# A change to a kernel

A Trainium2 kernel in raw Bass. Each change is traced through the code before it is run; then its result is given, and at the end why.

## The inputs

From the reference program:

~~~python
D_MODEL = 2048
BATCH = 1
SEQ = 256
DEPTH = 1
HEAD_DIM = 128
N_HEADS_DSA = 8
N_HEADS_MOBA = 8
KV_LATENT = 256
IDX_HEADS = 16
IDX_DIM = 64
DSA_TOPK_MAX = 256
MOBA_BLOCK = 256
MOBA_TOPK_MAX = 3
N_MEM = 256
N_HEADS_MEM = 4
D_FF = -(-8 * D_MODEL // (3 * 256)) * 256
ATTN_Q_BLOCK = 128
MOBA_Q_BLOCK = 64
DSA_WIDTH = N_HEADS_DSA * HEAD_DIM
MOBA_WIDTH = N_HEADS_MOBA * HEAD_DIM
MEM_WIDTH = N_HEADS_MEM * HEAD_DIM
SPLIT_SIZES = (DSA_WIDTH, KV_LATENT, IDX_HEADS * IDX_DIM, IDX_DIM, IDX_HEADS,
               MOBA_WIDTH, MOBA_WIDTH, MOBA_WIDTH, D_MODEL, D_MODEL)
IN_WIDTH = sum(SPLIT_SIZES)
ALPHA = (2.0 * DEPTH) ** 0.25
BETA = (8.0 * DEPTH) ** -0.25
LN_EPS = 1e-5
CHUNK = 64
Q_BLOCK = 128
N_HEADS = 4
BRANCH_W = N_HEADS * HEAD_DIM
N_BRANCH = 3
LEFT_CHUNKS = 8
BAND = (LEFT_CHUNKS + 1) * CHUNK
MAX_REL = 128
N_REL = 2 * MAX_REL + 1
QKVG_COLS = N_BRANCH * 4 * BRANCH_W
IN_COLS = QKVG_COLS + N_HEADS + N_BRANCH * D_MODEL
EPS = 1e-6
NEG = -1e30
def setup_inputs(seed=0):
    out = dict(first_inputs(seed))
    for name, value in second_inputs(seed + 1).items():
        if name != "x":
            out[name + "_2"] = value
    return out
def setup_inputs(seed=0):
    import zlib
    import numpy as np
    out = dict(_drawn_inputs(seed))
    spreads = {}
    factors = {'b_gate': 8.0,
     'kv_norm_g': 8.0,
     'idx_k_norm_g': 8.0,
     'idx_k_norm_b': 8.0,
     'norm_g_2': 7.067,
     'b_f_2': 64.0,
     'b_gate_2': 8.0,
     'qk_norm_g_2': 8.0}
    for name, (base, spread) in spreads.items():
        noise = np.random.default_rng([zlib.crc32(name.encode()), seed]).standard_normal(out[name].shape)
        drawn = base * np.exp(spread * noise) if base else spread * noise
        out[name] = __import__('jax').numpy.asarray(drawn.astype(out[name].dtype))
    for name, factor in factors.items():
        out[name] = (out[name] * factor).astype(out[name].dtype)
    return out
~~~

## The kernel

This version passes the check below. Parts that the changes do not touch are left out, as marked.

~~~python
from contextlib import ExitStack, contextmanager
import concourse.bass as bass
from concourse import mybir
F32 = mybir.dt.float32
F32R = mybir.dt.float32r
ACT = mybir.ActivationFunctionType
ALU = mybir.AluOpType
AX = mybir.AxisListType
ds = bass.ds
P = 128
S = 256
R = S // P
D = 2048
KT = D // P
HD = 128
NB = 512
GK = 2
SLOTS = 4
AHEAD = 2
H_DSA, H_MOBA, H_MEM, H_B2 = 8, 8, 4, 4
# ... lines 21 to 23 left out
BR_W = H_B2 * HD
# ... lines 25 to 27 left out
SCALE = HD ** -0.5
# ... lines 29 to 35 left out
C_LAT = C_QDSA + H_DSA * HD
# ... lines 37 to 39 left out
C_VM = C_QM + 2 * H_MOBA * HD
C_GA = C_VM + H_MOBA * HD
# ... lines 42 to 52 left out
TOKENS = {
    "pe": ("s_done", "t_done", "x_done", "o_done"),
    "act": ("x_ready", "pt_ready", "idx_read"),
    "dve": ("s_read", "o_free", "relu_used"),
# ... lines 57 to 59 left out
        self.engine, self.per, self.local, self.loop_at = engine, per, {}, None
        self.base = {name: 1 for names in TOKENS.values() for name in names}
    def value(self, name, back=0):
        fixed = self.base.get(name, 0) + self.local.get(name, 0) - back
        if self.loop_at is None:
            return fixed
        i, key = self.loop_at
        step = self.per.get((key, name), 0)
        assert fixed > 0 or step == 0 or self.per.get("counting"), (key, name, fixed)
        return fixed + i * step if step else fixed
    def next(self, name, n=1):
        self.local[name] = self.local.get(name, 0) + n
        return self.value(name)
# ... lines 73 to 94 left out
def two_blocks(nc, a, out, per):
    ctx = ExitStack()
    with ctx:
        def sb(name, shape, dt=F32):
            return ctx.enter_context(nc.sbuf_tensor("b_" + name, shape, dt))
        sems = {}
        def sem(name):
            if name not in sems:
                sems[name] = ctx.enter_context(nc.semaphore("s_" + name))
            return sems[name]
# ... lines 105 to 111 left out
        ident = sb("ident", [P, P])
# ... lines 113 to 116 left out
        nat = sb("nat", [P, R, NB])
        logits = sb("logits", [P, 2, NB])
        probs_t = sb("probs_t", [P, NB])
        aux_a = sb("aux_a", [P, NB])
        aux_b = sb("aux_b", [P, NB])
        q_st = sb("q_st", [P, S])
        v_st = sb("v_st", [P, R, HD])
# ... lines 124 to 126 left out
        logf = sb("logf", [P, R, H_B2])
        f_a = sb("f_a", [P, R, H_B2])
        f_b = sb("f_b", [P, R, H_B2])
        c_q = sb("c_q", [P, R, H_B2])
        stats = sb("stats", [P, R, 4, 6])
        mv = sb("mv", [P, R, 2])
        sd = sb("sd", [P, R * 4])
        rstd = sb("rstd", [P, R * 4])
# ... lines 135 to 140 stand in the diff
            with ExitStack() as own:
                return [own.enter_context(nc.sbuf_tensor("b_" + n, s, t)) for n, s, t in shapes]
        (qi_st, relu_s, score, lat_nat, lat_t, kidx2, kidx_t, w_uk_st, w_uv_st, bias_d, bias_m, w_idx, kv_g,
         ik_g, ik_b) = shared(
            ("qi_st", [P, 2, S], F32),
            ("relu_s", [P, CW], F32),
            ("score", [P, CW], F32),
            ("lat_nat", [P, R, LAT], F32),
# ... lines 149 to 152 left out
            ("w_uv_st", [P, 2, HD], F32),
# ... lines 154 to 168 left out
        (qkm_t, vm, qi_t, qd_t, oh, ol, gate_a) = shared(
            ("qkm_t", [P, 2 * H_MOBA, S], F32), ("vm", [P, R, H_MOBA * HD], F32),
# ... lines 171 to 174 left out
        (mem_nat, mem_hi, mem_lo, kmem_t, vmem) = shared(
            ("mem_nat", [P, R, D], F32), ("mem_hi", [P, KT, S], F32R), ("mem_lo", [P, KT, S], F32R),
            ("kmem_t", [P, H_MEM, S], F32), ("vmem", [P, R, H_MEM * HD], F32))
        (qmem_t, om_h, om_l) = shared(
            ("qmem_t", [P, H_MEM, S], F32), ("om_h", [P, H_MEM, S], F32R), ("om_l", [P, H_MEM, S], F32R))
        (ff_h, ff_l) = shared(("ff_h", [P, 4 * 4, S], F32R), ("ff_l", [P, 4 * 4, S], F32R))
        (q2_t, k2_t, v2, s2_t, y_h, y_l, gate2, merged2) = shared(
            ("q2_t", [P, H_B2, S], F32), ("k2_t", [P, H_B2, S], F32), ("v2", [P, R, BR_W], F32),
            ("s2_t", [P, H_B2, S], F32), ("y_h", [P, H_B2, S], F32R), ("y_l", [P, H_B2, S], F32R),
            ("gate2", [P, R, D], F32), ("merged2", [P, R, D], F32))
# ... lines 185 to 190 stand in the diff
            return x.rearrange("p a n -> p (a n)")
        def width(g):
            return NB if not isinstance(g, int) or g >= KT // GK else FIRST_W
        @block.sync
        def _(sp):
            c = Counts("sp", per)
            def group(w, row, col, n=NB):
                slot = c.local.get("g", 0) + (c.base.get("g", 0))
# ... lines 199 to 202 left out
                for at, width_, to in ((col, n, 0),) if n == NB else ((C_LAT, LAT, 0), (C_KIDX, KIDX_W, LAT)):
                    src = w[row:row + GK * P, ds(at, width_)].rearrange("(t p) n -> p t n", p=P)
                    sp.dma_start(stage[:, slot, :, to:to + width_], src).then_inc(sem(f"landed{slot}"), 16)
# ... lines 206 to 258 left out
        def _(pool):
            c = Counts("pool", per)
            def load(dst, src, name, **how):
                pool.dma_start(dst, src, **how).then_inc(sem(name), 16)
            def rows(v):
                return v.partition_broadcast(P)
            pool.memset(ident[:, :], 0.0).then_inc(sem("pool_step"), 1)
            pool.wait_ge(sem("pool_step"), c.next("pool_step"))
            pool.affine_select(out=ident[:, :], in_=ident[:, :], compare_op=ALU.not_equal, fill=1.0,
                               base=0, pattern=[[-1, P]], channel_multiplier=1).then_inc(sem("ident"), 1)
# ... lines 269 to 320 left out
            with c.loop(pool, "dsa", H_DSA - 1) as i:
# ... lines 322 to 324 left out
                pool.wait_ge(sem("o_done"), c.next("o_done"))
                load(w_uv_st[:, :, :], a["w_uv"][ds((i + 1) * LAT, LAT), :].rearrange("(t p) n -> p t n", p=P),
                     "uv")
            def stage_heads(name, n, q_src, v_src):
                with c.loop(pool, name, n) as i:
                    pool.wait_ge(sem("s_done"), i + c.at(name + "s"))
                    pool.tensor_copy(q_st[:, :], flat(q_src[:, ds(i, 1), :])).then_inc(sem("q_staged"), 1)
                    pool.wait_ge(sem("o_done"), i + c.at(name + "o"))
                    pool.tensor_copy(v_st[:, :, :], v_src[:, :, ds(i * HD, HD)]).then_inc(sem("v_staged"), 1)
# ... lines 334 to 362 left out
            for m in range(3):
                pool.wait_ge(sem("norm_ready"), m + 1)
                for n in (2, 3):
# ... lines 366 to 371 left out
                    for r in range(R):
                        x = x_res[:, r, cols]
                        pool.wait_ge(sem("pool_step"), c.value("pool_step", 1))
                        pool.tensor_tensor(x, x, vec_a[:, cols], ALU.mult).then_inc(sem("pool_step"), 1)
# ... lines 376 to 388 left out
            for n in range(3):
# ... lines 390 to 395 left out
                if n == 0:
                    pool.wait_ge(sem("s_read"), c.at("forget"))
                    for h in range(H_B2):
                        for lo, hi in TILE_COLS:
                            src = bass.AP(tensor=ext.tensor, offset=ext.offset + h * (2 * S - 1) + P,
# ... lines 401 to 406 left out
        def _(pe):
            c = Counts("pe", per)
            mm, T = nc.tensor.matmul, nc.tensor.transpose
# ... lines 410 to 480 left out
            def scores(pairs):
                pe.wait_ge(sem("s_read"), c.value("s_read"))
# ... lines 483 to 488 left out
            def turn_probs():
                pe.wait_ge(sem("p_ready"), c.next("p_ready"))
                pe.wait_ge(sem("pt_ready"), c.value("pt_ready"))
                for j in range(3):
                    ins = T(ps[:, PT, j * P:(j + 1) * P], logits[:, 0, j * P:(j + 1) * P], ident[:, :])
                ins.then_inc(sem("t_done"), 1)
# ... lines 495 to 498 left out
            def outputs():
                pe.wait_ge(sem("pt_ready"), c.value("pt_ready"))
                pe.wait_ge(sem("o_free"), c.value("o_free"))
                pe.wait_ge(sem("v_staged"), c.next("v_staged"))
                weigh(OT, 0, v_st[:, 0, :], v_st[:, 1, :]).then_inc(sem("o_done"), 1)
# ... lines 504 to 506 left out
            pe.wait_ge(sem("ident"), 1)
# ... lines 508 to 518 left out
            T(ps[:, TP, S:S + P], kidx2[:, 0, :], ident[:, :]).then_inc(sem("tp_done"), 1)
            for r in range(R):
                for ct in range(2):
                    ins = T(ps[:, TP + 1, ct * S + r * P:ct * S + (r + 1) * P],
                            lat_nat[:, r, ct * P:(ct + 1) * P], ident[:, :])
# ... lines 524 to 528 left out
            with c.loop(pe, "qk_m", 4):
                pe.wait_ge(sem("qi_staged"), c.next("qi_staged"))
                def index_head(j):
# ... lines 532 to 536 left out
                    for t, (lo, hi) in enumerate(TILE_COLS):
                        ins = mm(ps[:, AUX, lo:hi], qi_st[half, n // 2, t * P:(t + 1) * P],
# ... lines 539 to 546 left out
            with c.loop(pe, "dsa", 4) as i:
                def query_latent(h):
                    pe.wait_ge(sem("uk"), c.next("uk", 16))
                    pe.wait_ge(sem("x_ready"), c.value("x_ready"))
                    for ct in range(2):
                        ins = mm(ps[:, AUX, ct * S:(ct + 1) * S], w_uk_st[:, ct * P:(ct + 1) * P],
# ... lines 553 to 555 left out
                def lat_scores():
                    pe.wait_ge(sem("x_ready"), c.value("x_ready"))
                    scores([(aux_a[:, ct * S:(ct + 1) * S], lambda n, ct=ct: lat_t[:, ct, 0:n])
                            for ct in range(2)])
                def lat_outputs():
                    pe.wait_ge(sem("pt_ready"), c.value("pt_ready"))
                    pe.wait_ge(sem("x_ready"), c.value("x_ready"))
                    for ct in range(2):
                        ins = weigh(AUX, ct * S, lat_nat[:, 0, ct * P:(ct + 1) * P],
# ... lines 565 to 567 left out
                def value_up():
                    pe.wait_ge(sem("uv"), c.next("uv", 16))
                    pe.wait_ge(sem("x_ready"), c.value("x_ready"))
                    pe.wait_ge(sem("o_free"), c.value("o_free"))
                    for ct in range(2):
                        ins = mm(ps[:, OT, 0:S], w_uv_st[:, ct, :], aux_b[:, ct * S:(ct + 1) * S],
                                 start=ct == 0, stop=ct == 1)
                    ins.then_inc(sem("o_done"), 1)
                    c.next("o_free")
# ... lines 577 to 596 left out
            pe.wait_ge(sem("o_free"), c.value("o_free"))
# ... lines 598 to 618 left out
            pe.wait_ge(sem("o_free"), c.value("o_free"))
# ... lines 620 to 625 left out
            with c.loop(pe, "w_out", 3):
                weights()
            pe.wait_ge(sem("mem"), 16)
            feed_weights(mem_nat, lambda t: None, hi=mem_hi, lo=mem_lo)
            turn(left)
            weights(hi=mem_hi, lo=mem_lo)
            feed_weights(x_res, normed(0))
            turn(left)
# ... lines 634 to 662 stand in the diff
            for b in range(4):
                weights(kts=4, hi=om_h, lo=om_l)
            def turn_last(j):
                if j == 0:
                    turn(left)
            for f0, nf in FFN_PARTS:
                if f0 == 0:
                    feed_weights(x_res, normed(1))
# ... lines 671 to 685 left out
            def forget_logits(j):
# ... lines 687 to 689 left out
                for kt in range(KT):
                    for x in (x_hi, x_lo):
                        ins = mm(ps[0:2 * H_B2, AUX, 0:S], wf2[:, kt, :], x[:, kt, :],
                                 start=kt == 0 and x is x_hi, stop=kt == KT - 1 and x is x_lo)
                ins.then_inc(sem("f_done"), 1)
            for n in range(3):
                def turn_at_3(j):
                    if j == 3:
                        turn(nat_ready)
                    if n == 0 and j == 4:
                        pe.wait_ge(sem("f_nat"), 1)
                        for r in range(R):
                            ins = T(ps[:, AUX, S + r * 8:S + (r + 1) * 8], f_t[:, r * P:(r + 1) * P],
                                    ident[0:2 * H_B2, 0:2 * H_B2])
# ... lines 704 to 707 left out
                def forget_at(j):
                    if n == 0 and j == 0:
                        pe.wait_ge(sem("logf_ready"), 1)
                        mm(ps[:, AUX, 0:4], upto[:, 0, 0:P], logf[:, 0, :], start=True, stop=True)
                        mm(ps[:, AUX, 4:8], upto[:, 0, P:S], logf[:, 0, :], start=True, stop=False)
                        mm(ps[:, AUX, 4:8], upto[:, 1, P:S], logf[:, 1, :], start=False, stop=True)\
                            .then_inc(sem("f_done"), 1)
                    if n == 0 and j % 2 == 1:
                        pe.wait_ge(sem("ck_in"), c.next("ck_in"))
                        for t in range(R):
                            ins = mm(ps[:, AUX, 0:S], ones[:, :], aux_a[:, t * S:(t + 1) * S],
# ... lines 719 to 733 left out
                with c.loop(pe, f"branch{n}", 4) as i:
# ... lines 735 to 742 left out
                    def stick(j):
                        if j == 0:
                            pe.wait_ge(sem("q_staged"), c.next("q_staged"))
                            pe.wait_ge(sem("s_read"), c.value("s_read"))
                            for t, (lo, hi) in enumerate(((0, S), (S, CW))):
                                ins = mm(ps[:, SC, lo:hi], q_st[:, t * P:(t + 1) * P],
                                         q2_t[:, ds(i, 1), t * P:S], start=True, stop=True)
                            ins.then_inc(sem("s_done"), 1)
                            c.next("s_read")
                        if j == 3:
                            pe.wait_ge(sem("p_ready"), c.next("p_ready"))
                            mm(ps[:, PT, 0:S], lower[:, :], aux_b[:, 0:S], start=True, stop=False)
                            mm(ps[:, PT, P:S], ones[:, :], aux_b[:, S:CW], start=False, stop=True)
                            mm(ps[:, PT, S:CW], lower[:, :], aux_b[:, S:CW], start=True, stop=True)\
                                .then_inc(sem("t_done"), 1)
                            c.next("pt_ready")
# ... lines 759 to 761 left out
                pe.wait_ge(sem("o_free"), c.value("o_free"))
# ... lines 763 to 772 left out
        def _(act):
# ... lines 774 to 801 left out
            def evac(dst, func=ACT.Copy, nat_free=True, scale=None):
                for r in range(R):
# ... lines 804 to 807 left out
                    act.activation(dst(r), ps[:, ACC + r, :], func, scale=by).then_inc(sem(f"tile_out{r}"), 1)
# ... lines 809 to 815 left out
            def hi_batch(dst, t, scale=None):
# ... lines 817 to 819 left out
                else:
                    for k in range(2):
                        ins = act.activation(dst[:, k, :], ps[:, TP + t % 2, k * S:(k + 1) * S], ACT.Identity,
                                             scale=scale[:, 2 * t + k:2 * t + k + 1])
# ... lines 824 to 839 left out
            def exps():
                act.wait_ge(sem("nmax"), c.next("nmax"))
                c.next("s_read")
                for t, (lo, hi) in enumerate(TILE_COLS):
                    ins = act.activation(logits[:, 0, lo:hi], logits[:, 0, lo:hi], ACT.Exp,
                                         bias=nmax[:, t:t + 1], accum_out=rsum[:, t:t + 1])
                ins.then_inc(sem("exp_done"), 1)
            def probs_out(used):
                act.wait_ge(sem("t_done"), c.next("t_done"))
                act.wait_ge(sem(used), c.value(used))
                act.activation(probs_t[:, 0:CW], ps[:, PT, 0:CW], ACT.Copy).then_inc(sem("pt_ready"), 1)
            def out_hi(dst):
                act.wait_ge(sem("o_done"), c.next("o_done"))
                act.activation(dst, ps[:, OT, 0:S], ACT.Copy).then_inc(sem("oh_done"), 1)
# ... lines 854 to 870 left out
            with c.loop(act, "qk_m", 4):
                def index_head(j):
                    if j % 2:
                        act.wait_ge(sem("idx_done"), c.next("idx_done"))
                        act.wait_ge(sem("relu_used"), c.value("relu_used"))
                        act.activation(relu_s[:, :], ps[:, AUX, 0:CW], ACT.Relu).then_inc(sem("idx_read"), 1)
# ... lines 877 to 884 left out
            with c.loop(act, "dsa", 4) as i:
                def aux_out(dst, used):
                    act.wait_ge(sem("x_done"), c.next("x_done"))
                    act.wait_ge(sem(used), c.value(used))
                    act.activation(dst[:, :], ps[:, AUX, :], ACT.Copy).then_inc(sem("x_ready"), 1)
                def dsa(j):
                    if j in (0, 2):
                        aux_out(aux_a, "s_done")
# ... lines 893 to 897 left out
                    elif j == 4:
                        aux_out(aux_b, "o_done")
                        c.next("s_done")
                        exps()
                    elif j == 5:
                        out_hi(flat(oh[:, ds(i * 2, 1), :]))
                    elif j == 6:
                        probs_out("x_done")
                    elif j == 7:
                        aux_out(aux_b, "o_done")
                        out_hi(flat(oh[:, ds(i * 2 + 1, 1), :]))
# ... lines 909 to 920 left out
            with c.loop(act, "moba", 4) as i:
                def moba(j):
                    if j in (0, 3):
                        if j == 3:
                            out_hi(flat(oh[:, ds(i * 2, 1), :]))
                        exps()
                    if j in (2, 5):
                        probs_out("o_done")
                    if j == 6:
                        out_hi(flat(oh[:, ds(i * 2 + 1, 1), :]))
# ... lines 931 to 940 left out
            c.next("tp_done", 2)
            def ln_root(j):
                if j == 0:
                    root(sd[:, 0:R])
            weights(hook=ln_root)
            evac(lambda r: vmem[:, r, :])
            feed_weights(x_hi)
            to_nat()
# ... lines 949 to 969 stand in the diff
            root(sd[:, 0:R])
            def hidden(feeding=False, hook=None):
                if feeding:
                    feed_weights(x_hi)
                else:
                    weights(hook=hook)
                evac(lambda r: silu_g[:, r, :], ACT.Silu, nat_free=False)
# ... lines 977 to 996 left out
            act.activation(wf2[:, :, 0:H_B2], wf[:, :, :], ACT.Copy).then_inc(sem("wf_hi"), 1)
            def squares(j):
# ... lines 999 to 1005 left out
                if n == 0:
                    act.wait_ge(sem("t_done"), c.value("t_done"))
                for r in range(R):
                    ins = act.activation(logits[:, r, :], x_res[:, r, n * NB:(n + 1) * NB], ACT.Square,
                                         accum_out=ssq[:, r * 4 + n:r * 4 + n + 1])
                    ins.then_inc(sem("squares"), 1)
                    act.wait_ge(sem("squares"), c.next("squares"))
            def log1p_exp(x, src, count):
                act.wait_ge(sem(count), c.next(count))
                act.activation(x, src, ACT.Abs).then_inc(sem("act_step"), 1)
                act.wait_ge(sem("act_step"), c.next("act_step"))
                act.activation(x, x, ACT.Exp, scale=-1.0).then_inc(sem("act_step"), 1)
                act.wait_ge(sem("act_step"), c.next("act_step"))
                act.activation(x, x, ACT.Ln, bias=1.0).then_inc(sem("ln_done"), 1)
            for n in range(3):
# ... lines 1021 to 1043 left out
                evac(lambda r: v2[:, r, :], ACT.Identity, nat_free=False, scale=rms)
                tiles = c.value("tile_out1")
                with c.loop(act, f"branch{n}", 4) as i:
                    def soft(j):
                        if j == 0:
                            exps()
                        if j == 3:
                            probs_out("o_done")
                    def stick(j):
                        if j == 0:
                            log1p_exp(aux_b[:, 0:CW], logits[:, 1, 0:CW], "s_read")
                        if j == 3:
                            c.next("t_done")
                            act.wait_ge(sem("nmax"), c.next("nmax"))
                            act.wait_ge(sem("o_done"), c.value("o_done"))
                            act.activation(probs_t[:, 0:CW], logits[:, 0, 0:CW], ACT.Exp)\
                               .then_inc(sem("pt_ready"), 1)
                    def both(j):
                        (soft if n < 2 else stick)(j)
                        if j == 5:
                            c.next("o_done")
                            act.wait_ge(sem("y_ready"), c.next("y_ready"))
                            act.activation(flat(y_h[:, ds(i, 1), :]), aux_a[:, 0:S], ACT.Copy)\
                               .then_inc(sem("oh_done"), 1)
# ... lines 1068 to 1083 left out
        def _(dve):
            c = Counts("dve", per)
            def split():
# ... lines 1087 to 1092 left out
                dve.tensor_tensor(w_lo[:, slot, :, 0:n], stage[:, slot, :, 0:n],
                                  w_hi[:, slot, :, 0:n].bitcast(F32), ALU.subtract).then_inc(sem("lo_done"), 1)
# ... lines 1095 to 1112 left out
            def heads_in(dst, scale=None):
                for t in range(2):
                    dve.wait_ge(sem("tp_done"), c.next("tp_done"))
                    src = ps[:, TP + t, :].rearrange("p (k s) -> p k s", k=2)
# ... lines 1117 to 1147 left out
            def inverse_root(x, n, mean, eps):
                dve.tensor_scalar(sd[:, 0:n], x, mean, eps, ALU.mult, ALU.add).then_inc(sem("var"), 1)
                dve.wait_ge(sem("root"), c.next("root"))
                dve.reciprocal(rstd[:, 0:n], sd[:, 0:n]).then_inc(sem("dve_step"), 1)
                dve.wait_ge(sem("dve_step"), c.next("dve_step"))
            def logits_in(bias, op=ALU.add):
                dve.wait_ge(sem("s_done"), c.next("s_done"))
                dve.wait_ge(sem("t_done"), c.value("t_done"))
                dve.scalar_tensor_tensor(out=logits[:, 0, 0:CW], in0=ps[:, SC, 0:CW], scalar=SCALE,
                                         in1=bias, op0=ALU.mult, op1=op).then_inc(sem("s_read"), 1)
                dve.wait_ge(sem("s_read"), c.next("s_read"))
                for t, (lo, hi) in enumerate(TILE_COLS):
                    ins = dve.tensor_reduce(nmax[:, t:t + 1], logits[:, 0, lo:hi], AX.X, ALU.max)
                ins.then_inc(sem("dve_step"), 1)
                dve.wait_ge(sem("dve_step"), c.next("dve_step"))
                dve.tensor_scalar(nmax[:, :], nmax[:, :], -1.0, None, ALU.mult).then_inc(sem("nmax"), 1)
            def normalise(tiles, x, ready=("exp_done",)):
                dve.wait_ge(sem(ready[0]), c.next(ready[0]))
                dve.reciprocal(rinv[:, :], rsum[:, :]).then_inc(sem("dve_step"), 1)
                dve.wait_ge(sem("dve_step"), c.next("dve_step"))
                for t, (lo, hi) in enumerate(tiles):
                    ins = dve.tensor_scalar(x[:, lo:hi], x[:, lo:hi], rinv[:, t:t + 1], None, ALU.mult)
                ins.then_inc(sem("p_ready"), 1)
# ... lines 1171 to 1173 left out
            def out_lo(hi, lo):
                dve.wait_ge(sem("oh_done"), c.next("oh_done"))
                c.next("o_done")
                dve.tensor_tensor(lo, ps[:, OT, 0:S], hi.bitcast(F32), ALU.subtract).then_inc(sem("o_free"), 1)
            def gates_in(gate, vec, i, by=None):
                for r in range(R):
                    tile_done(r)
                    out_, bias = gate[:, r, ds(i * NB, NB)], vec[:, ds(i * NB, NB)]
# ... lines 1182 to 1197 left out
            def residual(i, alpha, stat):
                cols = ds(i * NB, NB)
                for r in range(R):
                    tile_done(r)
                    x = x_res[:, r, cols]
                    dve.scalar_tensor_tensor(out=x, in0=x, scalar=alpha, in1=ps[:, ACC + r, :],
                                             op0=ALU.mult, op1=ALU.add).then_inc(sem(f"tile_out{r}"), 1)
# ... lines 1205 to 1207 left out
                        dve.bn_stats(flat(stats[:, r, ds(i, 1), :]), x_res[:, r, cols]).then_inc(sem("dve_step"), 1)
                        dve.wait_ge(sem("dve_step"), c.next("dve_step"))
            def centre(cols):
                for r in range(R):
                    x = x_res[:, r, cols]
                    dve.scalar_tensor_tensor(out=x, in0=x, scalar=mv[:, r, 0:1], in1=vec_a[:, cols],
                                             op0=ALU.subtract, op1=ALU.mult).then_inc(sem("dve_step"), 1)
# ... lines 1215 to 1218 left out
                    dve.wait_ge(sem("dve_step"), c.value("dve_step", 1 - r))
# ... lines 1220 to 1222 left out
            def norm_root(vecs):
                for r in range(R):
                    dve.bn_aggr(mv[:, r, :], flat(stats[:, r, :, :])).then_inc(sem("dve_step"), 1)
                    dve.wait_ge(sem("dve_step"), c.next("dve_step"))
# ... lines 1227 to 1231 left out
                dve.reciprocal(rstd[:, 0:R], sd[:, 0:R]).then_inc(sem("norm_ready"), 1)
# ... lines 1233 to 1252 left out
                dve.bn_stats(stats[:, r, 0, :], kidx2[:, r, 0:IDX_D]).then_inc(sem("dve_step"), 1)
                dve.wait_ge(sem("dve_step"), c.next("dve_step"))
                dve.bn_aggr(mv[:, r, :], stats[:, r, 0, :]).then_inc(sem("dve_step"), 1)
                dve.wait_ge(sem("dve_step"), c.next("dve_step"))
            inverse_root(mv[:, :, 1], R, 1.0, LN_EPS)
            dve.wait_ge(sem("small"), 48)
            for r in range(R):
                x = kidx2[:, r, 0:IDX_D]
                dve.scalar_tensor_tensor(out=x, in0=x, scalar=mv[:, r, 0:1], in1=ik_g[:, :],
                                         op0=ALU.subtract, op1=ALU.mult).then_inc(sem("dve_step"), 1)
                dve.wait_ge(sem("dve_step"), c.next("dve_step"))
                dve.scalar_tensor_tensor(out=x, in0=x, scalar=rstd[:, r:r + 1], in1=ik_b[:, :],
                                         op0=ALU.mult, op1=ALU.add).then_inc(sem("dve_step"), 1)
                dve.wait_ge(sem("dve_step"), c.next("dve_step"))
                ins = dve.tensor_copy(kidx2[:, r, IDX_D:2 * IDX_D], x)
            ins.then_inc(sem("nat_ready"), 1)
            for r in range(R):
                dve.tensor_tensor(aux_a[:, 0:LAT], lat_nat[:, r, :], lat_nat[:, r, :], ALU.mult)\
                    .then_inc(sem("dve_step"), 1)
                dve.wait_ge(sem("dve_step"), c.next("dve_step"))
                dve.tensor_reduce(ssq[:, r:r + 1], aux_a[:, 0:LAT], AX.X, ALU.add).then_inc(sem("dve_step"), 1)
                dve.wait_ge(sem("dve_step"), c.next("dve_step"))
            inverse_root(ssq[:, 0:R], R, 1.0 / LAT, LN_EPS)
            for r in range(R):
                ins = dve.scalar_tensor_tensor(out=lat_nat[:, r, :], in0=lat_nat[:, r, :],
                                               scalar=rstd[:, r:r + 1], in1=kv_g[:, :],
                                               op0=ALU.mult, op1=ALU.mult)
# ... lines 1280 to 1287 left out
            dve.tensor_copy(kidx_t[:, :], ps[:, TP, 0:S]).then_inc(sem("tp_free"), 1)
            dve.wait_ge(sem("tp_done"), c.next("tp_done"))
            dve.tensor_copy(lat_t[:, :, :], ps[:, TP + 1, :].rearrange("p (k s) -> p k s", k=2))\
# ... lines 1291 to 1297 left out
            with c.loop(dve, "qk_m", 4) as i:
                def index_head(j):
# ... lines 1300 to 1302 left out
                    for t, (lo, hi) in enumerate(TILE_COLS):
                        ins = dve.scalar_tensor_tensor(
                            out=score[:, lo:hi], in0=relu_s[:, lo:hi],
                            scalar=flat(w_idx[:, t:t + 1, ds(i * 4 + j // 2, 1)]),
                            in1=score[:, lo:hi], op0=ALU.mult, op1=ALU.add)
# ... lines 1308 to 1315 left out
                    dve.max(best8[:, :], score[:, lo:hi]).then_inc(sem("dve_step"), 1)
                    dve.wait_ge(sem("dve_step"), c.next("dve_step"))
                    dve.match_replace(out=score[:, lo:hi], in_to_replace=best8[:, :],
                                      in_values=score[:, lo:hi], imm_value=TAKEN).then_inc(sem("dve_step"), 1)
                    dve.wait_ge(sem("dve_step"), c.next("dve_step"))
            dve.tensor_tensor(score[:, :], score[:, :], causal[:, :], ALU.add).then_inc(sem("dve_step"), 1)
            dve.wait_ge(sem("dve_step"), c.next("dve_step"))
# ... lines 1323 to 1325 left out
            dve.tensor_scalar(score[:, :], score[:, :], TAKEN / 2, NEG, ALU.is_gt, ALU.mult)\
                .then_inc(sem("dve_step"), 1)
            dve.wait_ge(sem("dve_step"), c.next("dve_step"))
            dve.tensor_tensor(bias_d[:, :], bias_m[:, :], score[:, :], ALU.add).then_inc(sem("dve_step"), 1)
            dve.wait_ge(sem("dve_step"), c.next("dve_step"))
            dve.wait_ge(sem("vec"), 32)
            with c.loop(dve, "dsa", 4) as i:
                def dsa(j):
                    if j == 0:
                        dve.tensor_scalar(bias_d[:, :], bias_d[:, :], 0.5, None, ALU.mult).then_inc(sem("dve_step"), 1)
                        dve.wait_ge(sem("dve_step"), c.next("dve_step"))
                    if j in (1, 4):
                        softmax(bias_d[:, :])
                    if j in (3, 6):
                        c.next("t_done")
                    if j == 3:
                        dve.tensor_scalar(bias_d[:, :], bias_d[:, :], 0.5, None, ALU.mult).then_inc(sem("dve_step"), 1)
                        dve.wait_ge(sem("dve_step"), c.next("dve_step"))
                    if j == 5:
                        out_lo(flat(oh[:, ds(i * 2, 1), :]), flat(ol[:, ds(i * 2, 1), :]))
                    if j == 7:
                        gates_in(gate_a, vec_a, i)
                        out_lo(flat(oh[:, ds(i * 2 + 1, 1), :]), flat(ol[:, ds(i * 2 + 1, 1), :]))
# ... lines 1349 to 1354 left out
            with c.loop(dve, "moba", 4) as i:
                def moba(j):
                    if j in (0, 3):
                        if j == 3:
                            out_lo(flat(oh[:, ds(i * 2, 1), :]), flat(ol[:, ds(i * 2, 1), :]))
                        dve.tensor_scalar(bias_m[:, :], bias_m[:, :], 0.5, None, ALU.mult).then_inc(sem("dve_step"), 1)
                        dve.wait_ge(sem("dve_step"), c.next("dve_step"))
                        softmax(bias_m[:, :])
                    if j in (2, 5):
                        c.next("t_done")
                    if j == 6:
                        out_lo(flat(oh[:, ds(i * 2 + 1, 1), :]), flat(ol[:, ds(i * 2 + 1, 1), :]))
# ... lines 1367 to 1383 left out
            heads_in(lambda t: kmem_t[:, 2 * t:2 * t + 2, :])
            def norm_in(j):
                if j == 0:
                    norm_root(64)
                if 1 <= j <= 4:
                    norm_chunk(j - 1)
            weights(hook=norm_in)
            skip_block()
# ... lines 1392 to 1411 stand in the diff
            norm_root(96)
            def hidden(feeding=False, hook=None):
                if feeding:
                    feed_weights(x_hi, x_lo, norm=norm_chunk)
                else:
                    weights(hook=hook)
                skip_block()
                weights()
                for r in range(R):
# ... lines 1421 to 1424 left out
                    dve.tensor_tensor(nat[:, r, :], ps[:, ACC + r, :], silu_g[:, r, :], ALU.mult)\
# ... lines 1426 to 1449 left out
            dve.tensor_tensor(wf2[:, :, H_B2:], wf[:, :, :], wf2[:, :, 0:H_B2].bitcast(F32), ALU.subtract)\
               .then_inc(sem("wf_split"), 1)
            def head_norm(j):
                if n == 2 or j != 0:
                    return
                for r in range(R):
                    dve.wait_ge(sem(f"tile_out{r}"), c.value(f"tile_out{r}"))
                    dve.tensor_tensor(aux_b[:, :], nat[:, r, :], nat[:, r, :], ALU.mult).then_inc(sem("dve_step"), 1)
                    dve.wait_ge(sem("dve_step"), c.next("dve_step"))
                    dve.tensor_reduce(ssq[:, r * 4:(r + 1) * 4],
                                      aux_b[:, :].rearrange("p (h d) -> p h d", h=4), AX.X, ALU.add)\
                        .then_inc(sem("dve_step"), 1)
                    dve.wait_ge(sem("dve_step"), c.next("dve_step"))
                inverse_root(ssq[:, :], 2 * 4, 1.0 / HD, EPS)
                for r in range(R):
                    x = nat[:, r, :].rearrange("p (h d) -> p h d", h=4)
                    by = rstd[:, r * 4:(r + 1) * 4].unsqueeze(2).to_broadcast([P, 4, HD])
                    ins = dve.tensor_tensor(x, x, by, ALU.mult)
                ins.then_inc(sem("nat_ready"), 1)
            for n in range(3):
                if n == 0:
                    feed_weights(x_hi, x_lo, g_col, norm_chunk)
                    dve.wait_ge(sem("squares"), 8)
                    dve.tensor_reduce(mv[:, :, 0], ssq[:, :].rearrange("p (r n) -> p r n", r=R), AX.X, ALU.add)\
                       .then_inc(sem("dve_step"), 1)
                    dve.wait_ge(sem("dve_step"), c.next("dve_step"))
                    dve.tensor_scalar(rms[:, :], mv[:, :, 0], 1.0 / D, EPS, ALU.mult, ALU.add)\
                       .then_inc(sem("var"), 1)
                    dve.wait_ge(sem("root"), c.next("root"))
                    dve.reciprocal(rms[:, :], rms[:, :]).then_inc(sem("rms_ready"), 1)
# ... lines 1480 to 1482 left out
                def k_hook(j):
# ... lines 1484 to 1487 left out
                    if n == 0 and j == 2:
                        dve.wait_ge(sem("f_done"), c.next("f_done"))
                        dve.tensor_copy(f_t[:, :], ps[0:2 * H_B2, AUX, 0:S]).then_inc(sem("f_nat"), 1)
                    if n == 0 and j == 5:
                        dve.wait_ge(sem("f_done"), c.next("f_done"))
                        for part, rest in ((0, bf_v), (1, f_a)):
                            for r in range(R):
                                z = ps[:, AUX, S + r * 8 + part * H_B2:S + r * 8 + (part + 1) * H_B2]
                                more = rest[:, :] if part == 0 else rest[:, r, :]
                                dve.scalar_tensor_tensor(out=f_a[:, r, :], in0=z, scalar=rms[:, r:r + 1], in1=more,
                                                         op0=ALU.mult, op1=ALU.add).then_inc(sem("az"), 1)
                            dve.wait_ge(sem("az"), 2 * (part + 1))
                        dve.wait_ge(sem("ln_done"), c.next("ln_done"))
                        dve.scalar_tensor_tensor(out=logf[:, :, :], in0=f_a[:, :, :], scalar=0.0, in1=f_b[:, :, :],
                                                 op0=ALU.min, op1=ALU.subtract).then_inc(sem("logf_ready"), 1)
# ... lines 1503 to 1511 left out
                def v_hook(j):
                    if n == 0:
                        h = j // 2
                        if j == 0:
                            dve.wait_ge(sem("f_done"), c.next("f_done"))
                            dve.tensor_copy(c_q[:, :, :],
                                            ps[:, AUX, 0:8].rearrange("p (r h) -> p r h", r=R))\
                                .then_inc(sem("dve_step"), 1)
                            dve.wait_ge(sem("dve_step"), c.next("dve_step"))
                        if j % 2 == 0:
                            for t in range(R):
                                ins = dve.tensor_scalar(aux_a[:, t * S:(t + 1) * S], upto[:, t, :],
# ... lines 1524 to 1532 left out
                            ins.then_inc(sem("dve_step"), 1)
                            dve.wait_ge(sem("dve_step"), c.next("dve_step"))
                    if j == 3:
                        heads_in(lambda t: s2_t[:, 2 * t:2 * t + 2, :])
                    if n == 1 and j >= 4:
                        h = j - 4
                        if h == 0:
                            dve.wait_ge(sem("rel"), 16 * 8)
                            dve.wait_ge(sem("t_done"), c.value("t_done"))
                        for lo, hi in TILE_COLS:
                            ins = dve.tensor_copy(logits[:, 0, lo:hi], bias4[:, h, lo:hi][:, ::-1])
                        ins.then_inc(sem("dve_step"), 1)
                        dve.wait_ge(sem("dve_step"), c.next("dve_step"))
                        dve.tensor_copy(bias4[:, h, :], logits[:, 0, 0:CW]).then_inc(sem("dve_step"), 1)
                        dve.wait_ge(sem("dve_step"), c.next("dve_step"))
                        for _, hi in TILE_COLS:
                            ins = dve.memset(bias4[0:CHUNK, h, hi - CHUNK:hi], NEG)
                        ins.then_inc(sem("dve_step"), 1)
                        dve.wait_ge(sem("dve_step"), c.next("dve_step"))
# ... lines 1552 to 1562 left out
                with c.loop(dve, f"branch{n}", 4) as i:
# ... lines 1564 to 1568 left out
                    def stick(j):
                        if j == 0:
                            dve.wait_ge(sem("s_done"), c.next("s_done"))
                            dve.wait_ge(sem("t_done"), c.value("t_done"))
                            dve.tensor_scalar(logits[:, 1, 0:CW], ps[:, SC, 0:CW], SCALE, None, ALU.mult)\
                                .then_inc(sem("s_read"), 1)
                            dve.wait_ge(sem("s_read"), c.next("s_read"))
# ... lines 1576 to 1578 left out
                                .then_inc(sem("dve_step"), 1)
                            dve.wait_ge(sem("dve_step"), c.next("dve_step"))
                            dve.tensor_tensor(aux_b[:, 0:CW], aux_b[:, 0:CW], strict_t[:, :], ALU.add)\
                                .then_inc(sem("dve_step"), 1)
                            dve.wait_ge(sem("dve_step"), c.next("dve_step"))
                            dve.tensor_scalar(aux_b[:, 0:CW], aux_b[:, 0:CW], 0.0, None, ALU.max)\
                                .then_inc(sem("p_ready"), 1)
                            dve.wait_ge(sem("p_ready"), c.next("p_ready"))
                            dve.tensor_tensor(logits[:, 1, 0:CW], logits[:, 1, 0:CW], strict_t[:, :],
                                              ALU.add).then_inc(sem("dve_step"), 1)
                            dve.wait_ge(sem("dve_step"), c.next("dve_step"))
                        if j == 3:
                            dve.wait_ge(sem("t_done"), c.next("t_done"))
                            dve.tensor_tensor(logits[:, 0, 0:CW], logits[:, 1, 0:CW], ps[:, PT, 0:CW],
                                              ALU.subtract).then_inc(sem("nmax"), 1)
                            c.next("pt_ready")
                    def both(j):
                        (soft if n < 2 else stick)(j)
                        if j == 5:
                            dve.wait_ge(sem("o_done"), c.next("o_done"))
                            dve.tensor_tensor(aux_a[:, 0:S], ps[:, OT, 0:S], flat(s2_t[:, ds(i, 1), :]),
                                              ALU.mult).then_inc(sem("y_ready"), 1)
                            dve.wait_ge(sem("y_ready"), c.next("y_ready"))
                            dve.wait_ge(sem("oh_done"), c.next("oh_done"))
                            dve.tensor_tensor(flat(y_l[:, ds(i, 1), :]), aux_a[:, 0:S],
                                              flat(y_h[:, ds(i, 1), :]).bitcast(F32), ALU.subtract)\
                               .then_inc(sem("o_free"), 1)
# ... lines 1606 to 1653 left out
~~~

## The check

Each version is built for the chip and then run in the instruction-level simulator with its race detector on. The run must end, and the outputs must be finite and agree with the reference within bounds. A version can fail by a data race, a semaphore race, a deadlock, NaN or inf, wrong values, a read of memory that it has not written, or a refusal by the build. The simulator fills memory that was never written with NaN and refuses most reads of bytes that still belong to an earlier tile.

## Change 1, to the kernel above

~~~diff
--- before.py
+++ after.py
@@ -135,6 +135,9 @@
         ssq = sb("ssq", [P, R * 4])
         rms = sb("rms", [P, R])
         nmax = sb("nmax", [P, R])
+        mem_max = sb("mem_max", [P, H_MEM, R])
+        mem_sum = sb("mem_sum", [P, H_MEM, R])
+        mem_inv = sb("mem_inv", [P, H_MEM, R])
         rsum = sb("rsum", [P, R])
         rinv = sb("rinv", [P, R])
         def shared(*shapes):
@@ -185,6 +188,10 @@
         x_in = gate_a
         ps = ctx.enter_context(nc.psum_tensor("b_ps", [P, 8, NB], F32))
         ACC, TP, SC, AUX, PT, OT = 0, 2, 4, 5, 6, 7
+        MEM_SC, MEM_PT = (ACC, ACC + 1, SC, AUX), (PT, TP, TP + 1, PT)
+        mem_exp = (logits[:, 0, :], logits[:, 1, :], nat[:, 0, :], nat[:, 1, :])
+        mem_pt = (probs_t, aux_a, probs_t, aux_a)
+        mem_out = [ps[:, bank, 0:S] for bank in (OT, ACC, OT, ACC)]
         ext = nc.dram_tensor("rel_ext", [H_B2, 2 * S - 1], F32).ap()
         block = ctx.enter_context(nc.Block())
         def flat(x):
@@ -634,29 +641,29 @@
             pe.wait_ge(sem("tp_free"), c.value("tp_free"))
             for r in range(R):
                 pe.wait_ge(sem(f"tile_out{r}"), c.value(f"tile_out{r}"))
-            def mem_scores(h):
-                pe.wait_ge(sem("s_read"), c.value("s_read", 1))
-                for r in range(R):
-                    ins = mm(ps[:, SC + h % 2, r * S:(r + 1) * S], qmem_t[:, h, r * P:(r + 1) * P],
+            pe.wait_ge(sem("s_read"), c.value("s_read"))
+            for h in range(H_MEM):
+                for r in range(R):
+                    ins = mm(ps[:, MEM_SC[h], r * S:(r + 1) * S], qmem_t[:, h, r * P:(r + 1) * P],
                              kmem_t[:, h, :], start=True, stop=True)
                 ins.then_inc(sem("s_done"), 1)
                 c.next("s_read")
-            mem_scores(0)
+            def mem_turn(h):
+                pe.wait_ge(sem("p_ready"), c.next("p_ready"))
+                for kt in range(2):
+                    for r in range(R):
+                        ins = T(ps[:, MEM_PT[h], kt * S + r * P:kt * S + (r + 1) * P],
+                                mem_exp[h][:, r * S + kt * P:r * S + (kt + 1) * P], ident[:, :])
+                ins.then_inc(sem("t_done"), 1)
+            mem_turn(0)
             for h in range(H_MEM):
                 if h + 1 < H_MEM:
-                    mem_scores(h + 1)
-                pe.wait_ge(sem("p_ready"), c.next("p_ready"))
-                pe.wait_ge(sem("pt_ready"), c.value("pt_ready"))
+                    mem_turn(h + 1)
+                pe.wait_ge(sem("pt_ready"), c.next("pt_ready"))
+                pe.wait_ge(sem("o_free"), c.value("o_free", 1))
                 for kt in range(2):
-                    for r in range(R):
-                        ins = T(ps[:, PT, kt * S + r * P:kt * S + (r + 1) * P],
-                                logits[:, h % 2, r * S + kt * P:r * S + (kt + 1) * P], ident[:, :])
-                ins.then_inc(sem("t_done"), 1)
-                pe.wait_ge(sem("pt_ready"), c.next("pt_ready"))
-                pe.wait_ge(sem("o_free"), c.value("o_free"))
-                for kt in range(2):
-                    ins = mm(ps[:, OT, 0:S], vmem[:, kt, h * HD:(h + 1) * HD],
-                             probs_t[:, kt * S:(kt + 1) * S], start=kt == 0, stop=kt == 1)
+                    ins = mm(mem_out[h], vmem[:, kt, h * HD:(h + 1) * HD],
+                             mem_pt[h][:, kt * S:(kt + 1) * S], start=kt == 0, stop=kt == 1)
                 ins.then_inc(sem("o_done"), 1)
                 c.next("o_free")
             pe.wait_ge(sem("o_free"), c.value("o_free"))
@@ -949,21 +956,23 @@
             c.next("tp_done", 2)
             def mem_exps(h):
                 act.wait_ge(sem("nmax"), c.next("nmax"))
-                act.wait_ge(sem("t_done"), c.value("t_done"))
-                for r in range(R):
-                    ins = act.activation(logits[:, h % 2, r * S:(r + 1) * S],
-                                         ps[:, SC + h % 2, r * S:(r + 1) * S], ACT.Exp, scale=SCALE,
-                                         bias=nmax[:, r:r + 1], accum_out=rsum[:, r:r + 1])
+                for r in range(R):
+                    ins = act.activation(mem_exp[h][:, r * S:(r + 1) * S],
+                                         ps[:, MEM_SC[h], r * S:(r + 1) * S], ACT.Exp, scale=SCALE,
+                                         bias=mem_max[:, h, r:r + 1], accum_out=mem_sum[:, h, r:r + 1])
                 ins.then_inc(sem("s_read"), 1)
                 c.next("s_read")
-            mem_exps(0)
-            for h in range(H_MEM):
-                if h + 1 < H_MEM:
-                    mem_exps(h + 1)
+            def mem_probs(h):
                 act.wait_ge(sem("t_done"), c.next("t_done"))
-                act.wait_ge(sem("o_done"), c.value("o_done"))
-                act.activation(probs_t[:, :], ps[:, PT, :], ACT.Copy).then_inc(sem("pt_ready"), 1)
-                out_hi(om_h[:, h, :])
+                act.activation(mem_pt[h][:, :], ps[:, MEM_PT[h], :], ACT.Copy).then_inc(sem("pt_ready"), 1)
+            def mem_upper(h):
+                act.wait_ge(sem("o_done"), c.next("o_done"))
+                act.activation(om_h[:, h, :], mem_out[h], ACT.Copy).then_inc(sem("oh_done"), 1)
+            act.wait_ge(sem("t_done"), c.value("t_done"))
+            for piece, h in ((mem_exps, 0), (mem_exps, 1), (mem_exps, 2), (mem_probs, 0), (mem_exps, 3),
+                             (mem_probs, 1), (mem_upper, 0), (mem_probs, 2), (mem_upper, 1), (mem_probs, 3),
+                             (mem_upper, 2), (mem_upper, 3)):
+                piece(h)
             for b in range(4):
                 weights(kts=4)
                 skip_block()
@@ -1392,20 +1401,31 @@
             feed_weights(x_hi, x_lo)
             skip_block()
             heads_in(lambda t: qmem_t[:, 2 * t:2 * t + 2, :])
-            def mem_max(h):
+            def mem_maxima(h):
                 dve.wait_ge(sem("s_done"), c.next("s_done"))
-                dve.wait_ge(sem("s_read"), c.value("s_read"))
-                src = ps[:, SC + h % 2, :].rearrange("p (r k) -> p r k", r=R)
-                dve.tensor_reduce(nmax[:, :], src, AX.X, ALU.max).then_inc(sem("dve_step"), 1)
+                src = ps[:, MEM_SC[h], :].rearrange("p (r k) -> p r k", r=R)
+                dve.tensor_reduce(mem_max[:, h, :], src, AX.X, ALU.max).then_inc(sem("dve_step"), 1)
                 dve.wait_ge(sem("dve_step"), c.next("dve_step"))
-                dve.tensor_scalar(nmax[:, :], nmax[:, :], -SCALE, None, ALU.mult).then_inc(sem("nmax"), 1)
-            mem_max(0)
-            for h in range(H_MEM):
-                normalise(((0, S), (S, 2 * S)), logits[:, h % 2, :], ("s_read",))
-                if h + 1 < H_MEM:
-                    mem_max(h + 1)
+                dve.tensor_scalar(mem_max[:, h, :], mem_max[:, h, :], -SCALE, None, ALU.mult)\
+                    .then_inc(sem("nmax"), 1)
+            def mem_norm(h):
+                dve.wait_ge(sem("s_read"), c.next("s_read"))
+                dve.reciprocal(mem_inv[:, h, :], mem_sum[:, h, :]).then_inc(sem("dve_step"), 1)
+                dve.wait_ge(sem("dve_step"), c.next("dve_step"))
+                for r in range(R):
+                    x = mem_exp[h][:, r * S:(r + 1) * S]
+                    ins = dve.tensor_scalar(x, x, mem_inv[:, h, r:r + 1], None, ALU.mult)
+                ins.then_inc(sem("p_ready"), 1)
                 c.next("t_done")
-                out_lo(om_h[:, h, :], om_l[:, h, :])
+            def mem_rest(h):
+                dve.wait_ge(sem("oh_done"), c.next("oh_done"))
+                c.next("o_done")
+                dve.tensor_tensor(om_l[:, h, :], mem_out[h], om_h[:, h, :].bitcast(F32), ALU.subtract)\
+                   .then_inc(sem("o_free"), 1)
+            for piece, h in ((mem_maxima, 0), (mem_maxima, 1), (mem_norm, 0), (mem_maxima, 2), (mem_norm, 1),
+                             (mem_maxima, 3), (mem_norm, 2), (mem_norm, 3), (mem_rest, 0), (mem_rest, 1),
+                             (mem_rest, 2), (mem_rest, 3)):
+                piece(h)
             for b in range(4):
                 weights(kts=4)
                 residual(b, ALPHA, True)
~~~

### Trace

1. Hunks in order.
- Hunk 1 adds `mem_max`, `mem_sum`, `mem_inv`, each [P, 4, 2] fp32, 96 bytes per partition in all.
- Hunk 2 names per-head resources. MEM_SC = banks (0, 1, 4, 5), MEM_PT = (6, 2, 3, 6), `mem_out` = banks (7, 0, 7, 0) columns 0:256, `mem_exp` = `logits` rows 0, 1 and `nat` rows 0, 1, `mem_pt` = (`probs_t`, `aux_a`, `probs_t`, `aux_a`).
- Hunk 3, PE: all four score groups first, transposes one head ahead, `o_free` waited one back, the `pt_ready` wait before the transposes removed.
- Hunk 4, ACT: new order of pieces; `mem_probs` has no `o_done` wait; the `t_done` wait stands once at the top.
- Hunk 5, DVE: per-head statistics, `s_read` wait in the maximum removed, new order.

2. Counts. Write s, n, p, t, q, o, u, f for `s_done`, `nmax`, `p_ready`, `t_done`, `pt_ready`, `o_done`, `oh_done`, `o_free`, relative to entry, and e for `s_read`. Each is raised four times, by one engine, as before. The `c.next` calls number four per name: PE on `s_read`, `p_ready`, `pt_ready`, `o_free`; ACT on `nmax`, `s_read`, `t_done`, `o_done`; DVE on `s_done`, `s_read`, `t_done`, `oh_done`, `o_done`. Later counts are unchanged.

3. Legality. Every matmul and transpose output lies in one bank (columns up to 512). `probs_t`, `aux_a` and `nat` rows are [P, 512] fp32. `mem_rest` takes one PSUM input. The new tiles are plain `sb` tensors, written by `mem_maxima`, the accumulator output and `mem_norm` before their readers. The `F32R` write to `om_h` has the form of `out_hi`. The build has nothing new to refuse.

4. Entry. Scores now write banks 0 and 1; PE first runs `pe.wait_ge(sem(f"tile_out{r}"), ...)` for both r, which covers the evacuation of ACC. Banks 2 and 3 get transposes after `pe.wait_ge(sem("tp_free"), ...)`. Bank 4 is covered by `s_read` at its full value. `nat` is overwritten by `mem_exps(2)`; its last reader is the PE turn that feeds `heads_in(qmem_t)`, which DVE waits for through `tp_done` before `mem_maxima` raises n. The lines of `turn` and `to_nat` are left out. `mem_turn(0)` writes bank 6 without a `pt_ready` wait; the earlier `outputs()` waited `pt_ready` at its full value, so the last copy out of bank 6 was already seen by PE. Entry closes.

5. Deadlock run. PE: S0..S3, T0 (p≥1), T1 (p≥2), O0 (q≥1, f≥-1), T2 (p≥3), O1 (q≥2, f≥0), T3 (p≥4), O2 (q≥3, f≥1), O3 (q≥4, f≥2), f≥4. DVE: M0, M1, N0 (e≥1), M2, N1 (e≥2), M3, N2 (e≥3), N3 (e≥4), R0..R3 (u≥h+1). ACT: E0, E1, E2 (n≥3), P0 (t≥1), E3 (n≥4), P1 (t≥2), U0 (o≥1), P2 (t≥3), U1 (o≥2), P3 (t≥4), U2, U3. E2 needs M2, after N0, after E0. P0 needs T0, after N0. E3 needs M3, after N1, after E1. P1 needs T1. O0 needs P0; U0 follows; R0 needs N3 (E3 done) and U0. O2 needs P2 and R0, neither of which needs O2. O3 needs P3 and R1. Every wait is met. The value f≥-1 is absolute base plus earlier counts less one, positive as the base is 1.

6. Score banks and statistics. Mh reads bank MEM_SC[h] after s≥h+1; Eh reads it after n≥h+1, raised behind Mh's `dve_step` wait, so DVE and ACT never share a bank at once. Each head has its own column of `mem_max` and `mem_sum`, so the removed `s_read` wait guarded nothing that remains shared. Nh waits e≥h+1, raised by the last exp.

7. Is bank 0 rewritten while E0 reads it? O1 writes bank 0 after q≥2; P1 waited t≥2, T1 waited p≥2, N1 waited e≥2, and so E0 is complete through a chain of semaphores.

8. Bank 6 twice. T3 overwrites what P0 copies. O0 stands before T3 on PE with `pe.wait_ge(sem("pt_ready"), c.next("pt_ready"))` at q≥1, and O1 at q≥2. P0 is done before T3 starts.

9. Banks 7 and 0 as outputs. O2 rewrites bank 7, read by U0 and R0; it waits `c.value("o_free", 1)` = local 2 less 1, f≥1, raised by R0, which waited u≥1. O3 waits f≥2 for R1 on bank 0. O0 waits f≥-1 only, while bank 7's last reader is the last `out_lo`; the printed `pe.wait_ge(sem("o_free"), c.value("o_free"))` at lines 597 and 619 took the full value earlier. R and U of one head are ordered by `oh_done`. The final f≥4 frees bank 0 for `weights`.

10. `probs_t` twice, with the `o_done` wait gone from the copy. P2 overwrites `probs_t`, which O0 reads. On ACT, U0 precedes P2 and runs `act.wait_ge(sem("o_done"), c.next("o_done"))` at o≥1, raised by O0's last matmul. The Trainium skill, "TensorE: Matmul & The Clock Gate", states that matmuls start and end in program order, so both matmuls of O0 are done. P3 overwrites `aux_a`, read by O1; U1 precedes it with o≥2. Both reuses are ordered. P0 and P1 overwrite data whose earlier PE readers lie before matmuls that signalled s, which the chain M, E, N, T, t carries to ACT.

11. `mem_exp` buffers. Each is written by Eh, scaled by Nh (after e), read by Th (after p). Afterwards `nat` and `logits` are next written after O3; ACT has waited t≥4 and o≥4, and DVE u≥4, so T2 and T3 are finished.

12. Values. Transposes map block (r, kt) to column kt·256 + r·128, as before. Two start groups in one score bank use disjoint columns and do not accumulate. O1 opens bank 0 with `start=kt == 0`, overwriting the old scores in 0:256. `accum_out` goes to a never-written `mem_sum`: does it add onto NaN? The Trainium skill, "ScalarE activation tables: per-element evaluation and per-set limits", places the sum in the engine's accumulator, not in the destination, and `rsum`, rewritten head after head, would give wrong sums were the old bytes added. The destination is overwritten.

13. Semaphore races. ACT raises e several times ahead of DVE's waits, but each semaphore has one incrementing engine here and waits name cumulative values, so each value belongs to one increment. `s_read` passes from DVE to ACT as incrementer; E0 follows n≥1 from DVE, later than DVE's earlier increments, which it waited on itself.

14. Weighing. No fault was found in counts, order or values. The riskiest new accesses are P2 and P3 overwriting `probs_t` and `aux_a`, closed by the `o_done` wait in `mem_upper` placed before each, and O2 on bank 7, closed by `c.value("o_free", 1)`. The remaining doubt lies in omitted entry code and the unsummed SBUF total. The forecast is a pass.

Verdict before the run: it passes the check (chance of passing: 82 in 100).

### Result

The version passed the check.

## Why change 1 passed

A near version failed with a data race:

~~~text
PsumBankConflict: PSUM bank conflict (core 0): PE WRITE(b_ps) and the earlier Activation READ(b_ps) both use PSUM bank 7, partitions 0-31, and nothing orders them: the earlier instruction is Activation instruction #418 and engine PE is only synchronized with Activation instructions through #417.
Prior Instruction I-10243 : ACT Activation wait:S[s_o_done]>=18 out=[dt.float32r@b_om_h_set:[[1024, 128], [1, 256]]] in=[dt.float32@b_ps_set+3584:[[4096, 128], [1, 256]], 0, 1, 0] func=ActivationFunctionType.Copy  update:S[s_oh_done]++1
[cut]
~~~

From that version to this one:

~~~diff
--- before.py
+++ after.py
@@ -192,5 +192,5 @@
         mem_exp = (logits[:, 0, :], logits[:, 1, :], nat[:, 0, :], nat[:, 1, :])
         mem_pt = (probs_t, aux_a, probs_t, aux_a)
-        mem_out = [ps[:, OT, (h % 2) * S:(h % 2 + 1) * S] for h in range(H_MEM)]
+        mem_out = [ps[:, bank, 0:S] for bank in (OT, ACC, OT, ACC)]
         ext = nc.dram_tensor("rel_ext", [H_B2, 2 * S - 1], F32).ap()
         block = ctx.enter_context(nc.Block())
~~~

The tightest place is PE's output group for head h+1 against the readers of head h's output. PE waits only `pe.wait_ge(sem("o_free"), c.value("o_free", 1))`, one head back, so head 1's matmuls may run while `mem_upper(0)` and `mem_rest(0)` read head 0's result. The line `mem_out = [ps[:, bank, 0:S] for bank in (OT, ACC, OT, ACC)]` puts neighbouring heads in banks 7 and 0. A bank returns after two heads, and there the wait covers it: head 2 needs the `o_free` of `mem_rest(0)`, which waited for `oh_done` from `mem_upper(0)`.

The near version kept all heads in bank 7, in alternating column halves. The Trainium skill, "PSUM — Partial Sum Buffer", states the rule: two engines on one bank and quadrant collide even at disjoint columns, as measured on trn2. The message applies the same rule. I-10243 reads `b_ps_set+3584` (7 × 512, bank 7, column 0) into `b_om_h_set` without offset, which is `mem_upper(0)`. The PE write is cut from the message; the printed waits leave only head 1's matmul into columns 256:512, since head 0's group precedes `mem_upper(0)` through `o_done` and heads 2 and 3 follow it through `o_free`. Its latest wait on ACT is `pt_ready` from `mem_probs(1)`, the piece directly before `mem_upper(0)`, which fits #417 against #418.

The trace in hindsight. Step 9 decided it: its values f≥1 for O2 and f≥2 for O3 recount correctly, and step 7 closed O1's write to bank 0 against E0. The trace never set O1 against U0, the pair the near version failed on; the banks listed in step 1 keep them apart. Step 4 rested on left-out lines (`turn`, `to_nat`, the calls of `outputs()`) and did not treat bank 5 at entry. The pass settles those entry doubts, the SBUF total and the `accum_out` question of step 12 for the build and the simulator; no chip run is shown.

To carry over. When a PE wait on PSUM readers is relaxed to one item back so that outputs overlap, check that consecutive outputs lie in different banks or different quadrants, since column halves of one bank and quadrant collide, and that the relaxed wait covers every reader of the bank when it returns.
